# A change to a kernel

A Trainium2 kernel in raw Bass. Each change is traced through the code before it is run; then its result is given, and at the end why.

## The inputs

From the reference program:

~~~python
D_MODEL = 1024
BATCH = 1
SEQ = 1024
DEPTH = 1
HEAD_DIM = 64
FOX_HEADS = 8
FOX_WIDTH = FOX_HEADS * HEAD_DIM
MLSTM_HEADS = 8
MLSTM_QK_DIM = 32
MLSTM_V_DIM = 64
MLSTM_QK_WIDTH = MLSTM_HEADS * MLSTM_QK_DIM
MLSTM_V_WIDTH = MLSTM_HEADS * MLSTM_V_DIM
MIX_WIDTH = FOX_WIDTH + MLSTM_V_WIDTH
CONV_WIDTH = 4
FOX_BLOCK = 128
MLSTM_CHUNK = 64
SPLIT_WIDTHS = (FOX_WIDTH, FOX_WIDTH, FOX_WIDTH, FOX_HEADS,
                MLSTM_QK_WIDTH, MLSTM_QK_WIDTH, MLSTM_V_WIDTH,
                MLSTM_HEADS, MLSTM_HEADS, MLSTM_V_WIDTH)
IN_PROJ_WIDTH = sum(SPLIT_WIDTHS)
N_EXPERTS = 32
TOP_K = 4
D_EXPERT = D_MODEL
SWIGLU_ALPHA = 1.702
SWIGLU_LIMIT = 7.0
MOE_BLOCK = 128
NORM_EPS = 1e-5
kernel_name = "hymba_fox_mlstm_moe_layer"
_drawn_inputs = setup_inputs
def setup_inputs(seed: int = 0) -> dict:
    key = jax.random.key(seed)
    ks = jax.random.split(key, 20)
    n = jax.random.normal
    L = DEPTH
    return {
        "x": n(ks[0], (BATCH, SEQ, D_MODEL), jnp.float32),
        "attn_norm_w": 1.0 + 0.02 * n(ks[1], (L, D_MODEL), jnp.float32),
        "w_in": n(ks[2], (L, D_MODEL, IN_PROJ_WIDTH), jnp.float32) * D_MODEL ** -0.5,
        "fox_f_bias": 3.0 + 0.5 * n(ks[3], (L, FOX_HEADS), jnp.float32),
        "fox_q_norm_w": 1.0 + 0.02 * n(ks[4], (L, HEAD_DIM), jnp.float32),
        "fox_k_norm_w": 1.0 + 0.02 * n(ks[5], (L, HEAD_DIM), jnp.float32),
        "fox_out_norm_w": 1.0 + 0.02 * n(ks[6], (L, FOX_WIDTH), jnp.float32),
        "mlstm_conv_w": 0.5 * n(ks[7], (L, CONV_WIDTH, 2 * MLSTM_QK_WIDTH), jnp.float32),
        "mlstm_i_bias": 0.1 * n(ks[8], (L, MLSTM_HEADS), jnp.float32),
        "mlstm_f_bias": 3.0 + 0.5 * n(ks[9], (L, MLSTM_HEADS), jnp.float32),
        "mlstm_out_norm_w": 1.0 + 0.02 * n(ks[10], (L, MLSTM_V_WIDTH), jnp.float32),
        "w_out": n(ks[11], (L, MIX_WIDTH, D_MODEL), jnp.float32) * MIX_WIDTH ** -0.5,
        "moe_norm_w": 1.0 + 0.02 * n(ks[12], (L, D_MODEL), jnp.float32),
        "router_w": n(ks[13], (L, D_MODEL, N_EXPERTS), jnp.float32) * D_MODEL ** -0.5,
        "router_b": 0.01 * n(ks[14], (L, N_EXPERTS), jnp.float32),
        "expert_w_gate_up": n(ks[15], (L, N_EXPERTS, D_MODEL, 2 * D_EXPERT), jnp.float32) * D_MODEL ** -0.5,
        "expert_b_gate_up": 0.01 * n(ks[16], (L, N_EXPERTS, 2 * D_EXPERT), jnp.float32),
        "expert_w_down": n(ks[17], (L, N_EXPERTS, D_EXPERT, D_MODEL), jnp.float32) * D_EXPERT ** -0.5,
        "expert_b_down": 0.01 * n(ks[18], (L, N_EXPERTS, D_MODEL), jnp.float32),
    }
def setup_inputs(seed=0):
    import zlib
    import numpy as np
    out = dict(_drawn_inputs(seed))
    spreads = {}
    factors = {'mlstm_i_bias': 8.0, 'expert_b_gate_up': 8.0, 'expert_b_down': 8.0}
    for name, (base, spread) in spreads.items():
        noise = np.random.default_rng([zlib.crc32(name.encode()), seed]).standard_normal(out[name].shape)
        drawn = base * np.exp(spread * noise) if base else spread * noise
        out[name] = __import__('jax').numpy.asarray(drawn.astype(out[name].dtype))
    for name, factor in factors.items():
        out[name] = (out[name] * factor).astype(out[name].dtype)
    return out
~~~

## The kernel

This version passes the check below. Parts that the changes do not touch are left out, as marked.

~~~python
import math
import concourse.bass as bass
from concourse import mybir
P = 128
D = 1024
S = 1024
TT = S // P
KT = D // P
H = 8
HD = 64
QK = 32
AUG = HD + 2
SC = 2 * HD
VA = HD + 1
NE = 32
TOPK = 4
CH = 512
# ... lines 18 to 28 left out
GU = 4
HC = CH // 2
C_FQ, C_FK, C_FV, C_FF, C_MQ, C_MV, C_MI, C_MF, C_MO = 0, 512, 1024, 1536, 1544, 2056, 2568, 2576, 2584
def layer_kernel(nc, A, out):
# ... lines 33 to 36 left out
    KB = 1024
    A_X = base
    A_W = A_X + 64 * KB
    A_RAW = A_W + 64 * KB
    A_E = A_RAW + 48 * KB
    class Region:
        def __init__(self, at, size):
            self.at, self.end = at, at + size
        def take(self, name, shape, dt=f32):
            n = 4
            for d in shape[1:]:
                n *= d
            t = nc.alloc_sbuf_tensor_at(name, shape, dt, offset=self.at)
            self.at += (n + 63) // 64 * 64
            assert self.at <= self.end, name
            return t
    rx = Region(A_X, 64 * KB)
    XH = rx.take("XH", [P, KT, S], f32r)
# ... lines 55 to 62 stand in the diff
    RAW = Region(A_RAW, 48 * KB).take("RAW", [P, 3, KT, CH])
    left = nc.sbuf_usable_end - A_E
    ext = Region(A_E, left)
    ident = ext.take("ident", [P, P])
    A_CONST = ext.at
    ones = ext.take("ones", [P, P])
    before = ext.take("before", [P, P])
    causal = ext.take("causal", [P, P])
# ... lines 71 to 84 left out
    MY = Region(A_RAW, 16 * KB).take("MY", [P, TT, CH])
# ... lines 86 to 99 left out
    r1c = Region(A_RAW + 32 * KB, 16 * KB)
    wb1 = r1c.take("wb1", [P, D])
    GH = r1c.take("GH", [P, KT, P], f32r)
# ... lines 103 to 108 stand in the diff
    kw = r2d.take("kw", [P, 2 * P])
    ysq = num.rearrange("p h c -> p (h c)")[:, 0:CH]
    cneg = Region(A_RAW, 4 * KB).take("cneg", [P, S], f32r)
# ... lines 112 to 131 left out
    ps = [bank_pairs[i // 2][:, (i % 2) * CH:(i % 2 + 1) * CH] for i in range(8)]
# ... lines 133 to 135 left out
        return nc.dram_tensor(name, shape, dt, kind="Internal").ap()
    dQ, dK, dC = dram("dQ", [S, 2 * CH]), dram("dK", [S, 2 * CH]), dram("dC", [2, H, S])
    dV, dMV, dMO = dram("dV", [S, CH]), dram("dMV", [S, CH]), dram("dMO", [S, CH])
# ... lines 139 to 148 left out
    def sem(name):
        held.append(nc.alloc_semaphore(name))
        return held[-1]
# ... lines 152 to 156 left out
    def tok(t):
        return slice(t * P, (t + 1) * P)
    def bc(ap, shape):
        return ap.broadcast_to(shape)
# ... lines 161 to 166 left out
        def link(ins):
            n[0] += 1
            ins.then_inc(s, 1)
            eng.wait_ge(s, n[0])
# ... lines 171 to 174 left out
    def transposes_of(pe, t, src, s_free, s_done):
        if t >= 2:
            pe.wait_ge(s_free, t - 1)
# ... lines 178 to 182 left out
    def hi_of(act, t, s_done, s_hi, to):
        act.wait_ge(s_done, t + 1)
        for g in range(2):
            ins = act.activation(to[:, 4 * g:4 * g + 4, tok(t)], ps[2 * (t % 2) + g][:].rearrange("p (k c) -> p k c", k=4), ACT.Copy)
        ins.then_inc(s_hi, 1)
    def lo_of(dve, t, s_hi, s_done, hi, lo):
        dve.wait_ge(s_hi, t + 1)
        for g in range(2):
            ins = dve.tensor_tensor(lo[:, 4 * g:4 * g + 4, tok(t)], ps[2 * (t % 2) + g][:].rearrange("p (k c) -> p k c", k=4),
                                    hi[:, 4 * g:4 * g + 4, tok(t)].bitcast(f32), ALU.subtract)
        ins.then_inc(s_done, 1)
    KINDS = ("mv", "qk", "mo", "q", "k", "v")
# ... lines 195 to 208 stand in the diff
    def slot(h):
        p = h - STEP0
        return (p // SLOTS_A_STEP, p % SLOTS_A_STEP) if p >= 0 else (None, p)
    AFTER = range(2 * NL, STEP0 + (TT + 1) * SLOTS_A_STEP)
    def stage12():
        s_x = [sem(f"s1_x{t}") for t in range(TT)]
        s_c, s_zero, s_gw, s_qkw = sem("s1_const"), sem("s1_zero"), sem("s1_gatew"), sem("s1_qkw")
        s_wb = sem("s1_wb")
        s_ss, s_rstd, s_xn, s_tp, s_hi, s_hT = (sem("s1_" + n) for n in ("ss", "rstd", "xn", "tp", "hi", "hT"))
        s_ghi, s_g = sem("s1_ghi"), sem("s1_g")
        s_raw = [sem(f"s1_raw{q}") for q in range(4)]
        s_whi, s_w, s_wused = sem("s1_whi"), sem("s1_w"), sem("s1_wused")
        s_out = sem("s1_out")
        s_free = {"dve": sem("s1_freed_dve"), "act": sem("s1_freed_act")}
# ... lines 223 to 228 stand in the diff
        s_u, s_cw, s_v, s_ow, s_mo = s2("u"), s2("convw"), [s2("v0"), s2("v1")], s2("outw"), [s2("mo0"), s2("mo1")]
        s_qzero, s_qz, s_uz, s_sel, s_init = s2("qzero"), s2("qz"), s2("uz"), s2("sel"), s2("init")
        s_cv, s_sg, s_qk, s_kt, s_ktok = s2("conv"), s2("sig"), s2("qkt"), s2("kt"), s2("ktok")
# ... lines 232 to 236 left out
        def staged_wait(eng, i):
            if i >= SR:
                if STAGED[i - SR] in NORMED:
                    eng.wait_ge(s_lq, NORMED[STAGED[i - SR]] + 1)
                else:
                    stored(eng, STAGED[i - SR])
        def stored(eng, x):
            i = STAGE_OF[x]
            eng.wait_ge(s_sent[i % SR], 16 * len([y for y in STAGED[i % SR:i + 1:SR] if y not in NORMED]))
        with nc.Block() as block:
            @block.sync
            def _(sp):
# ... lines 249 to 251 left out
                def store(x):
                    kind, j = x
                    i = STAGE_OF[x]
                    if kind in ("q", "k"):
                        sp.wait_ge(s_lq, NORMED[x] + 1)
                        sp.dma_start((dQ if kind == "q" else dK)[tok(j), :], parts[:].bitcast(f32).rearrange("p h a d -> p (h a d)")).then_inc(s_hsent, 16)
                        return
                    sp.wait_ge(s_free["act"], FREED[OUT_OF[x]][1])
                    to = {"v": dV, "mv": dMV, "mo": dMO}[kind]
                    sp.dma_start(to[tok(j), :], stage[:, i % SR].rearrange("p h c -> p (h c)")).then_inc(s_sent[i % SR], 16)
# ... lines 262 to 272 left out
                def piece(t, s):
                    if t is None:
# ... lines 275 to 281 left out
                        if s == -1:
                            sp.wait_ge(s_cn, 2)
                            sp.dma_start(dC[0], cneg[0:H].bitcast(f32)).then_inc(s_dC, 16)
                            sp.dma_start(dC[1], cneg2[0:H].bitcast(f32)).then_inc(s_dC, 16)
# ... lines 286 to 290 left out
                    elif t < TT:
# ... lines 292 to 295 left out
                        if s == 4:
                            if t >= 2:
# ... lines 298 to 303 stand in the diff
                    sp.dma_start(xin[:, t], x2[tok(t), :]).then_inc(s_x[t], 16)
                    if t <= 4:
                        q = t - 1
                        sp.dma_start(RW[:, 2 * q:2 * q + 2], w_in[:, 2 * q:2 * q + 2, COLS[0]:COLS[0] + CH]).then_inc(s_raw[q], 16)
                sp.wait_ge(s_zero, 1)
# ... lines 309 to 316 left out
                for j in range(TT):
                    if j == 1:
                        sp.wait_ge(s_w, 4)
                        weights(1)
                    store(("mv", j))
                sp.wait_ge(s_w, 8)
                weights(2)
                for u in range(NL):
                    n, j = LATE[u]
                    if j == 1 and n + 1 < len(KINDS):
                        sp.wait_ge(s_w, 4 * (n + 1))
                        weights(n + 1)
# ... lines 329 to 340 stand in the diff
            def _(pool):
                link = chain(pool, "s1_pool")
                pool.memset(ident[:], 0.0)
# ... lines 344 to 410 left out
                def piece(t, s):
                    if t is None:
                        if s == -2:
                            exponents(0)
                        return
                    if s == 5 and t + 1 < TT:
                        exponents(t + 1)
                    if s == 1 and t < TT:
                        weigh_keys(t)
# ... lines 420 to 426 stand in the diff
                    if last in NORMED:
                        scale(last)
                    piece(*slot(2 * u + 1))
# ... lines 430 to 432 left out
            def _(act):
                link = chain(act, "s1_act")
                def split_hi(n, q):
                    act.wait_ge(s_raw[q], 16 * (n + 1))
                    if n >= 1:
                        if q < 3:
                            act.wait_ge(s_wused, 3 * (n - 1) + q + 1)
                        else:
                            act.wait_ge(s_out, OUT_OF[KINDS[n - 1], TT - 1] + 1)
                    act.activation(WH1[:, 2 * q:2 * q + 2], RW[:, 2 * q:2 * q + 2], ACT.Copy).then_inc(s_whi, 1)
# ... lines 443 to 467 left out
                def piece(t, s):
# ... lines 469 to 512 left out
                for j in range(TT):
# ... lines 514 to 520 left out
                    act.activation(U[:, j // 2, 3 + (j % 2) * CH:3 + (j % 2 + 1) * CH], ps[4 + o % RING][:], ACT.Copy).then_inc(s_free["act"], 1)
# ... lines 522 to 524 left out
                act.activation(cneg[0:H], R[0:H], ACT.Copy, scale=-1.0).then_inc(s_cn, 1)
                for b in range(2):
                    act.wait_ge(s_tr, b + 1)
                    act.activation(TR[:, 4 * b:4 * b + 4, :].rearrange("p t c -> p (t c)"), ps[b][:], ACT.Copy).then_inc(s_e, 1)
                sigmoid(2)
                sigmoid(3)
                def rounded(x):
# ... lines 532 to 534 left out
                        act.wait_ge(s_dM, 16)
                        act.wait_ge(s_cn, 2)
# ... lines 537 to 548 stand in the diff
                            split_hi(n + 1, 2 * hf)
                            split_hi(n + 1, 2 * hf + 1)
                    if kind in ("q", "k"):
                        o = OUT_OF[kind, j]
                        act.wait_ge(s_out, o + 1)
                        i = NORMED[kind, j]
                        if i >= 1:
# ... lines 556 to 561 stand in the diff
            @block.vector
            def _(dve):
                link = chain(dve, "s1_dve")
                def split_lo(n, q):
                    dve.wait_ge(s_whi, 4 * n + q + 1)
                    ks = slice(2 * q, 2 * q + 2)
                    dve.tensor_tensor(WL1[:, ks], RW[:, ks], WH1[:, ks].bitcast(f32), ALU.subtract).then_inc(s_w, 1)
                def conv(c):
                    dve.wait_ge(s_u_freed, FREED[OUT_OF["qk", 2 * c + 1]][1])
# ... lines 571 to 627 left out
                def piece(t, s):
                    if t is None:
                        return
                    if t < TT:
                        if s == 2:
                            from_before(t)
                            weigh(t)
                        if s == 4:
                            numerator(t)
                        if s == 5:
                            state(t)
                        if s == 6:
                            quotient(t)
                    if s == 3 and t >= 1:
                        squares(t - 1)
# ... lines 643 to 702 left out
                dve.scalar_tensor_tensor(out=cneg2[0:H], in0=R[0:H], scalar=-1.0, in1=cneg[0:H].bitcast(f32), op0=ALU.mult, op1=ALU.subtract).then_inc(s_cn, 1)
# ... lines 704 to 706 left out
                dve.tensor_tensor(ex[:, 0], MB[:, 0:TT], TR[:, :, 64:64 + H], ALU.subtract)
                dve.tensor_tensor(ex[:, 1], TR[:, :, 32:32 + H], MB[:, 1:], ALU.subtract)
                dve.tensor_tensor(ex[:, 2], MB[:, 0:TT], MB[:, 1:], ALU.subtract)
# ... lines 710 to 716 stand in the diff
                            normed(last)
# ... lines 718 to 724 stand in the diff
                        sums(x)
                for h in AFTER:
                    piece(*slot(h))
            @block.tensor
            def _(pe):
                def group(x, between=None):
                    kind, j = x
                    o = OUT_OF[x]
                    n = KINDS.index(kind)
                    if o >= RING:
                        e, c = FREED[o - RING]
                        pe.wait_ge(s_free[e], c)
                    b = ps[4 + o % RING]
                    for k in range(KT):
                        if between is not None and k % 4 == 0:
                            between(k // 4)
                        if j == 0 and k % 2 == 0:
                            pe.wait_ge(s_w, 4 * n + k // 2 + 1)
                        if kind == "qk":
                            c, cols = tok(j // 2), slice((j % 2) * CH, (j % 2 + 1) * CH)
                            last = mm3(pe, b[:], WH1[:, k, c], WL1[:, k, c], XH[:, k, cols], XL[:, k, cols], k == 0, k == KT - 1)
                        else:
                            last = mm3(pe, b[:], XH[:, k, tok(j)], XL[:, k, tok(j)], WH1[:, k], WL1[:, k], k == 0, k == KT - 1)
                        if j == TT - 1 and k in (1, 3, 5):
                            last.then_inc(s_wused, 1)
                    last.then_inc(s_out, 1)
# ... lines 751 to 753 left out
                def keys(t):
                    if t == 0:
                        pe.wait_ge(s_e, 2)
                        pe.wait_ge(s_exin, 1)
                        pe.wait_ge(s_qk, 4)
                        pe.wait_ge(s_init, 1)
                    else:
                        pe.wait_ge(s_C, t)
                    for g in range(2):
                        last = pe.transpose(ps[2 + g][:, CH - P:CH], QKT[:, 2 + g, tok(t)], ident[:])
                    last.then_inc(s_kt, 1)
# ... lines 765 to 789 left out
                def piece(t, s):
                    if t is None:
                        if s == -4:
                            pe.wait_ge(s_R, 1)
                            for b in range(2):
                                for i in range(4):
                                    last = pe.transpose(ps[b][:, i * P:(i + 1) * P], R[:, tok(4 * b + i)], ident[:])
                                last.then_inc(s_tr, 1)
                        if s == -3:
                            pe.wait_ge(s_e, 2)
                            pe.matmul(ps[2][:, 0:TT * H], last_row[:], TR[:, :, 64:64 + H], start=True, stop=True).then_inc(s_mb, 1)
                    elif t < TT:
                        if s == 1:
                            keys(t)
                        if s == 2:
                            from_state(t)
                            scores(t)
                        if s == 4:
                            from_chunk(t)
                        if s == 5:
                            update(t)
# ... lines 811 to 819 left out
                for g in range(2):
                    o = OUT_OF["g", g]
                    e, c = FREED[o - RING]
                    pe.wait_ge(s_free[e], c)
                    cols = slice(g * CH, (g + 1) * CH)
                    for k in range(KT):
                        last = mm3(pe, ps[4 + o % RING][:], GH[:, k], GL[:, k], XH[:, k, cols], XL[:, k, cols], k == 0, k == KT - 1)
# ... lines 827 to 838 stand in the diff
    r3r = Region(A_RAW + 32 * KB, 16 * KB)
    qks = [r3r.take("qks0", [P, 2, H, 2, HD]), Region(A_RAW + 24 * KB, 8 * KB).take("qks1", [P, 2, H, 2, HD])]
    OE = r3r.take("OE", [P, 2, CH])
# ... lines 842 to 844 left out
    r3e = Region(E0, left - (E0 - A_E))
    VT = r3e.take("VT", [P, TT, H, VA])
    hots = Region(r3e.at, 4 * KB).take("hots", [P, H, P])
    PR = r3e.take("PR", [P, 2, CH])
# ... lines 849 to 857 stand in the diff
    zeros = r3e.take("zeros", [P, 2 * P])
    NMX = TT * H
# ... lines 860 to 871 left out
        return (5 + k, u % 7 // 2) if u < 21 and u % 7 % 2 == 0 else None
    def rows_after(u):
# ... lines 874 to 883 stand in the diff
    for u_ in range(NU):
        if prepared_after(u_):
            TURNS.append(("prep", *prepared_after(u_)))
# ... lines 887 to 891 left out
    TURN_OF = {x: n for n, x in enumerate(TURNS)}
    BY_ACT = {x: n for n, x in enumerate(x for x in TURNS if x[0] != "out")}
    s_wr = [[nc.alloc_semaphore(f"s4_raw{c}{q}") for q in range(4)] for c in range(2)]
    def load_out_weights(sp):
# ... lines 896 to 905 stand in the diff
        s_whi = s3("whi")
        s_oe, s_o, s_sq, s_fsum, s_mix = s3("oe"), s3("o"), s3("sq"), s3("fsum"), s3("mix")
        with nc.Block() as block:
# ... lines 909 to 939 stand in the diff
                sp.wait_ge(s_filled, 16 * (SLOTS // P - S * TOPK // P))
# ... lines 941 to 955 stand in the diff
                    pool.tensor_copy(KA[0:HD, 4 * g:4 * g + 4, tok(t)], KB_[0:HD, 4 * g:4 * g + 4, tok(t)]).then_inc(s_ka, 1)
                def head(n):
                    return MIX[:, 4 * (n // H):4 * (n // H) + 4, (n % H) * HD:(n % H + 1) * HD]
# ... lines 959 to 963 left out
                def finish(n):
# ... lines 965 to 967 left out
                    link(inv_root(pool, link, fsum[:, n % 2], fsum[:, n % 2], HD))
# ... lines 969 to 982 stand in the diff
                        keys(*x)
                    n = turned_after(u)
                    if n is not None:
# ... lines 986 to 992 left out
            def _(act):
                def prepared(t, i):
                    n = TURN_OF["prep", t, i]
                    act.wait_ge(s_T, n + 1)
# ... lines 997 to 1012 stand in the diff
                    act.wait_ge(s_S, u + 1)
# ... lines 1014 to 1016 left out
                def out_of(n):
                    act.wait_ge(s_pv, [u for u in LASTS if LASTS[u] == n][0] + 1)
                    if n >= 2:
# ... lines 1020 to 1030 stand in the diff
                rows(3)
                exponent(0)
                for u in range(NU):
# ... lines 1034 to 1042 left out
                    if q is not None:
                        act.wait_ge(s_wr[0][q], 16)
                        act.activation(WH[:, 0, 2 * q:2 * q + 2], WRAW[0][:, 2 * q:2 * q + 2], ACT.Copy).then_inc(s_whi, 1)
                out_of(NHEAD - 1)
            @block.vector
            def _(dve):
                link = chain(dve, "s3_dve")
                def queries(t, i):
                    g = i % 2
                    dve.wait_ge(s_ta, BY_ACT["prep", t, i] + 1)
                    dve.tensor_copy(QA[0:HD, t // 4, 4 * g:4 * g + 4, tok(t % 4)], QB[HD:P, t // 4, 4 * g:4 * g + 4, tok(t % 4)]).then_inc(s_qa, 1)
                def biggest(t, h):
                    v = t * H + h
                    dve.wait_ge(s_mx, v + 1)
                    if t >= 2 and h == 0:
                        dve.wait_ge(s_mcol, t - 1)
                    s_in = ps[v % 2][:, 0:(t + 1) * P] if t < 4 else pair(0, (t + 1) * P)
                    dve.tensor_reduce(nmax[:, t % 2, h:h + 1], s_in, X, ALU.max, negate=True).then_inc(s_nmax, 1)
                    if h == H - 1:
                        dve.wait_ge(s_nmax, v + 1)
                        if t >= 2:
# ... lines 1064 to 1070 stand in the diff
                    b = ps[6 + k % 2][:, 0:4 * VA].rearrange("p (t c) -> p t c", t=4)
                    link(dve.reciprocal(rl[:, n % 2], b[:, :, HD]))
                    dve.tensor_tensor(MIX[:, 4 * (n // H):4 * (n // H) + 4, (n % H) * HD:(n % H + 1) * HD], b[:, :, 0:HD],
                                      bc(rl[:, n % 2].unsqueeze(2), [P, 4, HD]), ALU.mult).then_inc(s_o, 1)
                def sums(n):
                    dve.wait_ge(s_sq, n + 1)
# ... lines 1077 to 1092 stand in the diff
                    x = prepared_after(u)
                    if x and x[1] >= 2:
                        queries(*x)
# ... lines 1096 to 1107 left out
            def _(pe):
                def free_turn(n):
                    if n >= 2:
                        x = TURNS[n - 2]
                        if x in BY_ACT:
                            pe.wait_ge(s_ta, BY_ACT[x] + 1)
                        else:
# ... lines 1115 to 1124 stand in the diff
                    v = t * H + h
                    if t < 4 and v >= 2:
# ... lines 1127 to 1146 stand in the diff
                    n = CH - c0
                    if u >= 2:
# ... lines 1149 to 1154 stand in the diff
                    if j >= 4 * s:
                        last = pe.matmul(o[:, 0:P], identR[:], causTR[:], start=False, stop=True)
                    last.then_inc(s_S, 1)
                def values(u):
# ... lines 1159 to 1166 stand in the diff
                    pe.matmul(ps[4 + n % 2][0:VA, c0:CH], VT[:, j, h], PR[:, u % 2, 0:CH - c0], start=j == 0, stop=j == 4 * s + 3).then_inc(s_pv, 1)
                def turn_out(n):
                    k = TURN_OF["out", n]
                    pe.wait_ge(s_oe, n + 1)
                    free_turn(k)
                    for t in range(4):
# ... lines 1173 to 1187 stand in the diff
                rows(3)
                scores(0)
# ... lines 1190 to 1290 left out
    HK = KT // 2
    TOP = ALPHA * LIMIT / (1.0 + math.exp(-ALPHA * LIMIT))
    s_raw = [nc.alloc_semaphore(f"s6_raw{i}") for i in range(3)]
    s_hi, s_w = nc.alloc_semaphore("s6_hi"), nc.alloc_semaphore("s6_w")
    s_ic, s_xg = nc.alloc_semaphore("s6_ic"), [nc.alloc_semaphore(f"s6_xg{h}") for h in range(2)]
    def load(sp, c, e):
        for g in range(2):
            if c < GU:
                dst = RAW[:, c % 3, :, g * HC:(g + 1) * HC]
                src = w_gu[bass.ds(e, 1), :, :, g * D + c * HC:g * D + (c + 1) * HC]
            else:
                dst = RAW[:, c % 3, g * HK:(g + 1) * HK]
                src = w_dn[bass.ds(e, 1), :, g * HK:(g + 1) * HK, (c - GU) * CH:(c - GU + 1) * CH]
# ... lines 1304 to 1321 left out
    def stage4():
# ... lines 1323 to 1327 left out
        s_whi, s_wlo, s_out, s_x1, s_ss, s_rs, s_h2, s_T, s_h2T, s_l, s_lg = (s4(n) for n in ("hi", "w", "out", "x1d", "ss", "rs", "h2", "T", "h2T", "l", "lg"))
# ... lines 1329 to 1331 left out
        s_it, s_one, s_sel, s_rank, s_one_r, s_tok_r, s_one_u, s_list, s_e = (s5(n) for n in ("iota", "ones", "sel", "rank", "one_r", "tok_r", "one_u", "list", "exp"))
# ... lines 1333 to 1335 left out
        with nc.Block() as block:
# ... lines 1337 to 1560 left out
            def _(pe):
                def mixed(t):
                    if t >= 1:
                        pe.wait_ge(s_mlo, t)
                    for k in range(KT):
                        src = MIX[:, t, k * P:(k + 1) * P] if k < 4 else MY[:, t, (k - 4) * P:(k - 3) * P]
# ... lines 1567 to 2072 left out
~~~

## The check

Each version is built for the chip and then run in the instruction-level simulator with its race detector on. The run must end, and the outputs must be finite and agree with the reference within bounds. A version can fail by a data race, a semaphore race, a deadlock, NaN or inf, wrong values, a read of memory that it has not written, or a refusal by the build. The simulator fills memory that was never written with NaN and refuses most reads of bytes that still belong to an earlier tile. The race detector takes semaphore waits and drains, with what follows from them, as order. Queue order serves between TensorE's matmuls and transposes, except in the row-tile case below; on another engine it does not order a compute instruction's write after an earlier compute instruction's read, whatever the distance. It also counts as data races, when nothing orders them, two engines on one PSUM bank and 32-partition quadrant, reads included; two matmuls from different row tiles of one tiling mode into one bank and quadrant; and two Pool instructions in which different Q7 cores both read or both write the same 16 partitions, the cores being counted from each operand's start partition. A wait on an engine's compute instruction covers its earlier compute instructions. Most reads of SBUF or PSUM bytes last written under another tensor's name are refused, padding included.

## Change 1, to the kernel above

~~~diff
--- before.py
+++ after.py
@@ -55,8 +55,10 @@
     XL = rx.take("XL", [P, KT, S], f32r)
     r1w = Region(A_W, 48 * KB)
     WH1 = r1w.take("WH1", [P, KT, CH], f32r)
+    RW = r1w.take("RW", [P, KT, CH])
     WL1 = r1w.take("WL1", [P, KT, CH], f32r)
-    RW = r1w.take("RW", [P, KT, CH])
+    QRAW = Region(A_W + 16 * KB, 12 * KB).take("QRAW", [P, 3, H, 2, HD])
+    KRAW = [Region(A_W + 28 * KB, 4 * KB).take("KRAW0", [P, H, 2, HD])]
     rw = Region(A_W, 64 * KB)
     WH = rw.take("WH", [P, 2, KT, CH], f32r)
     WL = rw.take("WL", [P, 2, KT, CH], f32r)
@@ -103,6 +105,12 @@
     GL = r1c.take("GL", [P, KT, P], f32r)
     R = r1c.take("R", [P, S])
     parts = Region(A_RAW + 44 * KB, 4 * KB).take("parts", [P, H, 2, HD], f32r)
+    KRAW.append(Region(A_RAW + 44 * KB, 4 * KB).take("KRAW1", [P, H, 2, HD]))
+    r3x = Region(A_X, 128 * KB)
+    KA = r3x.take("KA", [P, H, S], f32r)
+    KB_ = r3x.take("KB", [P, H, S], f32r)
+    CROW, MROW, STK = HD, HD + 2, HD + 2 + 2 * H
+    EARLY = 5
     r2d = Region(A_RAW + 32 * KB + 64, 12 * KB - 64)
     MBC = r2d.take("MBC", [P, 2, H, P])
     num = r2d.take("num", [P, H, VA])
@@ -195,14 +203,23 @@
     COLS = (C_MV, C_MQ, C_MO, C_FQ, C_FK, C_FV)
     LATE = [(n, j) for n in range(2, len(KINDS)) for j in range(TT)]
     NL = len(LATE)
-    OUTS = [("mv", j) for j in range(TT)] + [("g", 0), ("g", 1)] + [("qk", j) for j in range(TT)] + [(KINDS[n], j) for n, j in LATE]
+    def late(u):
+        return (KINDS[LATE[u][0]], LATE[u][1])
+    def early_keys(u):
+        kind, j = late(u)
+        return j - 2 if kind == "v" and 2 <= j < EARLY + 2 else None
+    OUTS = [("mv", j) for j in range(TT)] + [("g", 0), ("g", 1)] + [("qk", j) for j in range(TT)]
+    for u in range(NL):
+        if early_keys(u) is not None:
+            OUTS += [("kt", (early_keys(u), g)) for g in range(2)]
+        OUTS.append(late(u))
     OUT_OF = {x: i for i, x in enumerate(OUTS)}
-    READER = {"g": "dve", "q": "dve", "k": "dve", "v": "act", "mv": "act", "qk": "act", "mo": "act"}
+    READER = {"kt": "act", "g": "dve", "q": "dve", "k": "dve", "v": "act", "mv": "act", "qk": "act", "mo": "act"}
     RING = 4
     FREED = []
     for i, (kind, _) in enumerate(OUTS):
         FREED.append((READER[kind], len([x for x in OUTS[:i + 1] if READER[x[0]] == READER[kind]])))
-    STAGED = [x for x in OUTS if x[0] not in ("g", "qk")]
+    STAGED = [x for x in OUTS if x[0] not in ("g", "qk", "kt")]
     STAGE_OF = {x: i for i, x in enumerate(STAGED)}
     NORMED = {x: i for i, x in enumerate(x for x in OUTS if x[0] in ("q", "k"))}
     STEP0, SLOTS_A_STEP = 4, 7
@@ -223,6 +240,7 @@
         s_sq, s_ssq, s_rsq = sem("s1_sq"), sem("s1_ssq"), sem("s1_rsq")
         s_hq, s_lq, s_hsent, s_cn, s_dC = (sem("s1_" + n) for n in ("hq", "lq", "hsent", "cneg", "dC"))
         s_scaled, s_sent = sem("s1_scaled"), [sem(f"s1_sent{i}") for i in range(SR)]
+        s_kraw, s_qraw, s_kaug = [sem("s1_kraw0"), sem("s1_kraw1")], sem("s1_qraw"), sem("s1_kaug")
         s_e, s_ln, s_tr, s_R = (sem("s1_" + n) for n in ("e", "ln", "tr", "R"))
         def s2(n):
             return sem("s2_" + n)
@@ -298,6 +316,30 @@
                                 sp.wait_ge(s_mow, t - 1)
                             stored(sp, ("mo", t))
                             sp.dma_start(MOS[:, t % 2], dMO[tok(t), :]).then_inc(s_mo[t % 2], 16)
+                def raw_keys(t):
+                    if t == 1:
+                        sp.wait_ge(s_hsent, 16 * len(NORMED))
+                    if t >= 2:
+                        sp.wait_ge(s_out, OUT_OF["kt", (t - 2, 1)] + 1)
+                    sp.dma_start(KRAW[t % 2][:].rearrange("p h a d -> p (h a d)"), dK[tok(t), :]).then_inc(s_kraw[t % 2], 16)
+                def raw_rows(j):
+                    if j == 0:
+                        sp.wait_ge(s_w, 4 * len(KINDS))
+                        sp.wait_ge(s_hsent, 16 * (TT + 1))
+                        raw_keys(0)
+                        for t in range(3):
+                            sp.dma_start(QRAW[:, t].rearrange("p h a d -> p (h a d)"), dQ[tok(t), :]).then_inc(s_qraw, 16)
+                    if j == 1:
+                        raw_keys(1)
+                    if 3 <= j < EARLY + 1:
+                        raw_keys(j - 1)
+                    if 3 <= j < EARLY + 3:
+                        t = j - 3
+                        sp.wait_ge(s_free["act"], FREED[OUT_OF["kt", (t, 1)]][1])
+                        sp.dma_start(KA[0:HD, :, tok(t)].bitcast(f32), KB_[0:HD, :, tok(t)].bitcast(f32)).then_inc(s_kaug, 16)
+                    if j == 4:
+                        sp.wait_ge(s_out, OUT_OF["v", 3] + 1)
+                        sp.dma_start(KA[CROW:CROW + 2, :, 0:CH].bitcast(f32), dC[:, :, 0:CH]).then_inc(s_kaug, 16)
                 sp.dma_start(xin[:, 0], x2[tok(0), :]).then_inc(s_x[0], 16)
                 sp.dma_start(wb1[:], A["attn_norm_w"][0].partition_broadcast(P)).then_inc(s_wb, 16)
                 for t in range(1, TT):
@@ -329,12 +371,15 @@
                     for h in (2 * u, 2 * u + 1):
                         piece(*slot(h))
                     if u >= 2:
-                        store(OUTS[OUT_OF["mo", 0] + u - 2])
-                store(OUTS[-2])
-                store(OUTS[-1])
+                        store(late(u - 2))
+                    if KINDS[n] == "v":
+                        raw_rows(j)
+                store(late(NL - 2))
+                store(late(NL - 1))
                 for h in AFTER:
                     piece(*slot(h))
-                sp.wait_ge(s_hsent, 16 * len(NORMED))
+                sp.wait_ge(s_qraw, 48)
+                sp.wait_ge(s_kaug, 16 * (EARLY + 1))
                 for i in range(SR):
                     sp.wait_ge(s_sent[i], 16 * len([y for y in STAGED[i::SR] if y not in NORMED]))
             @block.gpsimd
@@ -420,7 +465,7 @@
                     if s == 4 and t >= 1:
                         finish(t - 1)
                 for u in range(NL):
-                    last = OUTS[OUT_OF["mo", 0] + u - 1] if u >= 1 else None
+                    last = late(u - 1) if u >= 1 else None
                     if last in NORMED:
                         root(last)
                     piece(*slot(2 * u))
@@ -537,12 +582,17 @@
                     else:
                         act.wait_ge(s_hsent, 16 * i)
                     act.activation(parts[:, :, 0 if x[0] == "k" else 1], stage[:, STAGE_OF[x] % SR], ACT.Copy).then_inc(s_hq, 1)
+                def keys_out(t):
+                    for g in range(2):
+                        o = OUT_OF["kt", (t, g)]
+                        act.wait_ge(s_out, o + 1)
+                        act.activation(KB_[:, 4 * g:4 * g + 4, tok(t)], ps[4 + o % RING][:].rearrange("p (h c) -> p h c", h=4), ACT.Copy).then_inc(s_free["act"], 1)
                 for u in range(NL):
                     n, j = LATE[u]
                     kind = KINDS[n]
                     for hf in range(2):
                         piece(*slot(2 * u + hf))
-                        before_last = OUTS[OUT_OF["mo", 0] + u - 2]
+                        before_last = late(u - 2) if u >= 2 else None
                         if hf == 1 and before_last in NORMED:
                             rounded(before_last)
                         if j == TT - 1 and n + 1 < len(KINDS):
@@ -556,6 +606,8 @@
                             act.wait_ge(s_ssq, i)
                         act.activation(sq[:], ps[4 + o % RING][:], ACT.Square).then_inc(s_sq, 1)
                     else:
+                        if early_keys(u) is not None:
+                            keys_out(early_keys(u))
                         evict((kind, j), ACT.Sigmoid if kind == "mo" else ACT.Copy)
                 for h in AFTER:
                     piece(*slot(h))
@@ -710,7 +762,7 @@
                 dve.tensor_scalar(ex[:, 3], TR[:, :, 96:96 + H], -1.0, None, ALU.mult).then_inc(s_exin, 1)
                 for u in range(NL):
                     n, j = LATE[u]
-                    x, last = (KINDS[n], j), OUTS[OUT_OF["mo", 0] + u - 1]
+                    x, last = (KINDS[n], j), late(u - 1) if u >= 1 else None
                     for hf in range(2):
                         piece(*slot(2 * u + hf))
                         if hf == 0 and last in NORMED:
@@ -718,7 +770,7 @@
                         if j == TT - 1 and n + 1 < len(KINDS):
                             split_lo(n + 1, 2 * hf)
                             split_lo(n + 1, 2 * hf + 1)
-                    before_last = OUTS[OUT_OF["mo", 0] + u - 2]
+                    before_last = late(u - 2) if u >= 2 else None
                     if before_last in NORMED:
                         rest(before_last)
                     if x in NORMED:
@@ -827,12 +879,21 @@
                     last.then_inc(s_out, 1)
                 for j in range(TT):
                     group(("qk", j))
+                def turn_keys(t):
+                    pe.wait_ge(s_kraw[t % 2], 16 * (t // 2 + 1))
+                    for g in range(2):
+                        o = OUT_OF["kt", (t, g)]
+                        e, c = FREED[o - RING]
+                        pe.wait_ge(s_free[e], c)
+                        for i in range(4):
+                            last = pe.transpose(ps[4 + o % RING][:, i * P:(i + 1) * P], KRAW[t % 2][:, 4 * g + i].rearrange("p a d -> p (a d)"), ident[:])
+                        last.then_inc(s_out, 1)
+                def inside(u, hf):
+                    piece(*slot(2 * u + hf))
+                    if hf == 1 and early_keys(u) is not None:
+                        turn_keys(early_keys(u))
                 for u in range(NL):
-                    n, j = LATE[u]
-                    group((KINDS[n], j), lambda hf: piece(*slot(2 * u + hf)))
-    r3x = Region(A_X, 128 * KB)
-    KA = r3x.take("KA", [P, H, S], f32r)
-    KB_ = r3x.take("KB", [P, H, S], f32r)
+                    group(late(u), lambda hf: inside(u, hf))
     QA = r3x.take("QA", [P, 2, H, CH], f32r)
     QB = r3x.take("QB", [P, 2, H, CH], f32r)
     MIX = Region(A_RAW + 16 * KB, 16 * KB).take("MIX", [P, TT, CH])
@@ -849,9 +910,7 @@
     identR = r3e.take("identR", [P, P], f32r)
     causR = r3e.take("causR", [P, P], f32r)
     causTR = r3e.take("causTR", [P, P], f32r)
-    MROW, CROW = HD, HD + 2 * H
-    STK = CROW + 2
-    mcol = r3e.take("mcol", [P, 2, CROW], f32r)
+    mcol = r3e.take("mcol", [P, 2, STK], f32r)
     nmax = r3e.take("nmax", [P, 2, H])
     rl = r3e.take("rl", [P, 2, 4])
     fsum = r3e.take("fsum", [P, 2, 4])
@@ -874,10 +933,10 @@
         return 4 + u // 7 - 1 if u in (8, 15, 22, 29) else None
     def turned_after(u):
         return LASTS.get(u - 2)
-    TURNS = [("prep", t, i) for t in range(2) for i in range(4)]
+    TURNS = [("prep", t, i) for t in range(2) for i in (2, 3)]
     for t_ in range(4):
         if t_ + 2 <= 4:
-            TURNS.extend(("prep", t_ + 2, i) for i in range(4))
+            TURNS.extend(("prep", t_ + 2, i) for i in (2, 3))
         if t_ >= 1:
             TURNS.append(("rows", t_ - 1))
     TURNS.append(("rows", 3))
@@ -896,10 +955,13 @@
         for c in range(2):
             for q in range(4):
                 sp.dma_start(WRAW[c][:, 2 * q:2 * q + 2], w_out[:, 2 * q:2 * q + 2, c * CH:(c + 1) * CH]).then_inc(s_wr[c][q], 16)
+    def vin(t):
+        return qks[t % 4 // 2][:, 0, 4 * (t % 2):4 * (t % 2) + 4].rearrange("p h a d -> p (h a d)")
     def stage3():
         def s3(n):
             return sem("s3_" + n)
-        s_ld, s_vl = [[s3(f"ld{i}{b}") for b in range(2)] for i in range(2)], [s3("vl0"), s3("vl1")]
+        s_ld, s_vl = [[s3(f"ld{i}{b}") for b in range(2)] for i in range(2)], [s3(f"vl{b}") for b in range(4)]
+        s_one = s3("one")
         s_fw, s_aug, s_const, s_hots, s_zero, s_filled, s_vt = (s3(n) for n in ("outw", "aug", "const", "hots", "zero", "filled", "vt"))
         s_T, s_ta, s_ka, s_qa = s3("T"), s3("turn_act"), s3("ka"), s3("qa")
         s_mx, s_nmax, s_mcol, s_S, s_P, s_pv = s3("mx"), s3("nmax"), s3("mcol"), s3("S"), s3("P"), s3("pv")
@@ -909,31 +971,30 @@
             @block.sync
             def _(sp):
                 def tile(t):
-                    for i, src in ((0, dK), (1, dQ)):
-                        if t >= 2:
-                            sp.wait_ge(s_T, TURN_OF["prep", t - 2, 2 * i + 1] + 1)
+                    for i, src in ((1, dQ), (0, dK)):
+                        if i == 0 and t < EARLY:
+                            continue
+                        if i == 0 and t == EARLY:
+                            sp.wait_ge(s_vt, TT)
+                        if t >= 5:
+                            sp.wait_ge(s_T, TURN_OF["prep", t - 2, 2 * i + 1 if t >= EARLY + 2 else 3] + 1)
                         sp.dma_start(qks[t % 2][:, i].rearrange("p h a d -> p (h a d)"), src[tok(t), :]).then_inc(s_ld[i][t % 2], 16)
-                tile(0)
-                for a in range(2):
-                    sp.dma_start(KA[CROW + a:CROW + a + 1].bitcast(f32).rearrange("p h s -> p (h s)"), dC[a:a + 1].rearrange("a h s -> a (h s)")).then_inc(s_aug, 16)
-                sp.dma_start(QA[CROW:CROW + 2].bitcast(f32).rearrange("p s h (r c) -> p (s h r) c", c=P), bc(ones[CROW:CROW + 2].unsqueeze(1), [2, 16 * H // 2, P])).then_inc(s_aug, 16)
-                tile(1)
-                sp.wait_ge(s_zero, 1)
-                sp.dma_start(QA[MROW:CROW].bitcast(f32).rearrange("p s h (r c) -> p (s h r) c", c=2 * P), bc(zeros[MROW:CROW].unsqueeze(1), [2 * H, 4 * H, 2 * P])).then_inc(s_aug, 16)
+                tile(3)
+                tile(4)
+                sp.dma_start(KA[CROW:CROW + 2, :, CH:S].bitcast(f32), dC[:, :, CH:S]).then_inc(s_aug, 16)
                 sp.wait_ge(s_hots, 1)
                 for h in range(H):
-                    sp.dma_start(KA[MROW:CROW, h].bitcast(f32).rearrange("p (r c) -> p r c", c=P), bc(hots[MROW:CROW, h].unsqueeze(1), [2 * H, TT, P])).then_inc(s_aug, 16)
+                    sp.dma_start(KA[MROW:STK, h].bitcast(f32).rearrange("p (r c) -> p r c", c=P), bc(hots[MROW:STK, h].unsqueeze(1), [2 * H, TT, P])).then_inc(s_aug, 16)
                 for t in range(TT):
-                    if t % 2 == 0 and t // 2 + 2 < TT:
-                        if t >= 2:
-                            tile(t // 2 + 1)
-                    if t >= 2:
-                        sp.wait_ge(s_vt, t - 1)
-                    sp.dma_start(OE[:, t % 2], dV[tok(t), :]).then_inc(s_vl[t % 2], 16)
+                    if t >= 4:
+                        sp.wait_ge(s_vt, t - 3)
+                    sp.dma_start(vin(t), dV[tok(t), :]).then_inc(s_vl[t % 4], 16)
                 sp.dma_start(fw[:], A["fox_out_norm_w"][0].partition_broadcast(P)).then_inc(s_fw, 16)
                 for t in range(5, TT):
                     tile(t)
                 for b in range(S * TOPK // P, SLOTS // P):
+                    if b == S * TOPK // P:
+                        sp.wait_ge(s_zero, 1)
                     sp.dma_start(dY[b * P:(b + 1) * P, :].rearrange("p (a c) -> p a c", a=4), bc(zeros[:].unsqueeze(1), [P, 4, 2 * P])).then_inc(s_filled, 16)
                 sp.wait_ge(s_S, UNIT_OF[1, H // 2, 0])
                 load_out_weights(sp)
@@ -941,15 +1002,15 @@
             @block.gpsimd
             def _(pool):
                 link = chain(pool, "s3_pool")
-                pool.memset(zeros[:], 0.0).then_inc(s_zero, 1)
+                pool.tensor_copy(causR[:], causal[:])
+                pool.tensor_copy(identR[:], ident[:]).then_inc(s_const, 1)
                 link(pool.memset(hots[:], 0.0))
                 for at in (MROW, MROW + H):
                     link(pool.affine_select(out=hots[:], in_=hots[:], compare_op=ALU.not_equal, fill=1.0,
                                             base=-at, pattern=[[-1, H], [0, P]], channel_multiplier=1))
                 pool.sem_inc(s_hots, 1)
-                pool.tensor_copy(identR[:], ident[:])
-                pool.tensor_copy(causR[:], causal[:])
                 pool.tensor_copy(causTR[:], causalT[:]).then_inc(s_const, 1)
+                pool.memset(zeros[:], 0.0).then_inc(s_zero, 1)
                 pool.memset(VT[:, :, :, HD:VA], 1.0)
                 def keys(t, g):
                     pool.wait_ge(s_ta, BY_ACT["prep", t, g] + 1)
@@ -969,14 +1030,10 @@
                     link(pool.tensor_tensor(head(n), head(n), bc(fsum[:, n % 2].unsqueeze(2), [P, 4, HD]), ALU.mult))
                     pool.tensor_tensor(head(n), head(n), bc(fw[:, (n % H) * HD:(n % H + 1) * HD].unsqueeze(1), [P, 4, HD]), ALU.mult).then_inc(s_mix, 1)
                 def values_in(t):
-                    pool.wait_ge(s_vl[t % 2], 16 * (t // 2 + 1))
-                    pool.tensor_copy(VT[:, t, :, 0:HD], OE[:, t % 2].rearrange("p (h d) -> p h d", h=H)).then_inc(s_vt, 1)
-                for t in range(5):
-                    for g in range(2):
-                        keys(t, g)
-                    if t < TT // 2:
-                        values_in(2 * t)
-                        values_in(2 * t + 1)
+                    pool.wait_ge(s_vl[t % 4], 16 * (t // 4 + 1))
+                    pool.tensor_copy(VT[:, t, :, 0:HD], vin(t).rearrange("p (h d) -> p h d", h=H)).then_inc(s_vt, 1)
+                for t in range(TT):
+                    values_in(t)
                 for u in range(NU):
                     x = prepared_after(u)
                     if x and x[1] < 2:
@@ -997,16 +1054,16 @@
                     g = i % 2
                     src = ps[6 + n % 2][:].rearrange("p (h c) -> p h c", h=4)
                     if i < 2:
-                        dst = KB_[:, 4 * g:4 * g + 4, tok(t)]
-                    else:
-                        dst = QB[:, t // 4, 4 * g:4 * g + 4, tok(t % 4)]
-                    act.activation(dst, src, ACT.Copy).then_inc(s_ta, 1)
+                        act.activation(KB_[:, 4 * g:4 * g + 4, tok(t)], src, ACT.Copy).then_inc(s_ta, 1)
+                        return
+                    ins = act.activation(QB[:, t // 4, 4 * g:4 * g + 4, tok(t % 4)], src, ACT.Copy)
+                    if t < 4:
+                        ins = act.activation(QA[0:HD, t // 4, 4 * g:4 * g + 4, tok(t % 4)], src[HD:P], ACT.Copy)
+                    ins.then_inc(s_ta, 1)
                 def rows(t):
                     n = TURN_OF["rows", t]
                     act.wait_ge(s_T, n + 1)
-                    if t == 0:
-                        act.wait_ge(s_aug, 16 * (4 + H))
-                    act.activation(QA[MROW:CROW, t // 4, :, tok(t % 4)], bc(ps[6 + n % 2][MROW:CROW, 0:P].unsqueeze(1), [2 * H, H, P]), ACT.Copy).then_inc(s_ta, 1)
+                    act.activation(QA[CROW:STK, t // 4, :, tok(t % 4)], bc(ps[6 + n % 2][CROW:STK, 0:P].unsqueeze(1), [STK - CROW, H, P]), ACT.Copy).then_inc(s_ta, 1)
                 def exponent(u):
                     s, h, j = UNITS[u]
                     n = CH - P * max(0, j - 4 * s)
@@ -1020,11 +1077,11 @@
                         act.wait_ge(s_T, TURN_OF["out", n - 2] + 1)
                     act.activation(OE[0:VA, n % 2], ps[4 + n % 2][0:VA], ACT.Copy).then_inc(s_oe, 1)
                 for t in range(2):
-                    for i in range(4):
+                    for i in (2, 3):
                         prepared(t, i)
                 for t in range(4):
                     if t + 2 <= 4:
-                        for i in range(4):
+                        for i in (2, 3):
                             prepared(t + 2, i)
                     if t >= 1:
                         rows(t - 1)
@@ -1064,7 +1121,7 @@
                             dve.wait_ge(s_T, TURN_OF["rows", t - 2] + 1)
                         m = mcol[:, t % 2, MROW:MROW + H]
                         link(dve.tensor_copy(m, nmax[:, t % 2]))
-                        dve.tensor_tensor(mcol[:, t % 2, MROW + H:CROW], nmax[:, t % 2], m.bitcast(f32), ALU.subtract).then_inc(s_mcol, 1)
+                        dve.tensor_tensor(mcol[:, t % 2, MROW + H:STK], nmax[:, t % 2], m.bitcast(f32), ALU.subtract).then_inc(s_mcol, 1)
                 def outputs(n):
                     k = TURN_OF["out", n]
                     dve.wait_ge(s_T, k + 1)
@@ -1077,16 +1134,15 @@
                     if n >= 2:
                         dve.wait_ge(s_mix, n - 1)
                     dve.tensor_reduce(fsum[:, n % 2], sq4[:, n % 2], X, ALU.add).then_inc(s_fsum, 1)
+                dve.memset(QA[CROW:CROW + 2, 0].bitcast(f32), 1.0).then_inc(s_one, 1)
                 link(dve.memset(mcol[:].bitcast(f32), 0.0))
-                for t in range(2):
-                    for i in (2, 3):
-                        queries(t, i)
+                link(dve.memset(mcol[:, :, CROW:CROW + 2].bitcast(f32), 1.0))
                 for t in range(4):
                     for h in range(H):
                         biggest(t, h)
-                    if t + 2 <= 4:
-                        for i in (2, 3):
-                            queries(t + 2, i)
+                for i in (2, 3):
+                    queries(4, i)
+                dve.memset(QA[CROW:CROW + 2, 1].bitcast(f32), 1.0).then_inc(s_one, 1)
                 for u in range(NU):
                     for v in maxima_after(u):
                         biggest(4 + v // H, v % H)
@@ -1115,10 +1171,12 @@
                             pe.wait_ge(s_o, x[1] + 1)
                 def prepare(t, i):
                     n = TURN_OF["prep", t, i]
-                    pe.wait_ge(s_ld[i // 2][t % 2], 16 * (t // 2 + 1))
+                    if t >= 3:
+                        pe.wait_ge(s_ld[i // 2][t % 2], 16 * ((t - (3 if i >= 2 else EARLY)) // 2 + 1))
                     free_turn(n)
                     for h in range(4):
-                        src = qks[t % 2][:, i // 2, 4 * (i % 2) + h].rearrange("p a d -> p (a d)")
+                        raw = qks[t % 2][:, i // 2] if t >= 3 else QRAW[:, t]
+                        src = raw[:, 4 * (i % 2) + h].rearrange("p a d -> p (a d)")
                         last = pe.transpose(ps[6 + n % 2][:, h * P:(h + 1) * P], src, ident[:])
                     last.then_inc(s_T, 1)
                 def maximum(t, h):
@@ -1127,20 +1185,26 @@
                         pe.wait_ge(s_nmax, v - 1)
                     if t >= 4:
                         pe.wait_ge(s_nmax, v)
+                    if t == 4 and h == 0:
+                        pe.wait_ge(s_one, 2)
                     if h % 4 == 0:
-                        pe.wait_ge(s_ka, 2 * t + h // 4 + 1)
-                        pe.wait_ge(s_qa, 2 * t + h // 4 + 1)
-                    q = QA[0:STK, t // 4, h, tok(t % 4)]
+                        if t >= EARLY:
+                            pe.wait_ge(s_ka, 2 * (t - EARLY) + h // 4 + 1)
+                        if t >= 4:
+                            pe.wait_ge(s_qa, 2 * (t - 4) + h // 4 + 1)
+                        else:
+                            pe.wait_ge(s_ta, BY_ACT["prep", t, 2 + h // 4] + 1)
+                    q = QA[0:MROW, t // 4, h, tok(t % 4)]
                     for g in range(t // 4 + 1):
                         n = min((t + 1) * P - g * CH, CH)
                         o = ps[v % 2] if t < 4 else ps[g]
-                        pe.matmul(o[:, 0:n], q, KA[0:STK, h, g * CH:g * CH + n], start=True, stop=g < t // 4)
+                        pe.matmul(o[:, 0:n], q, KA[0:MROW, h, g * CH:g * CH + n], start=True, stop=g < t // 4)
                     pe.matmul(o[:, n - P:n], identR[:], causR[:], start=False, stop=True).then_inc(s_mx, 1)
                 def rows(t):
                     n = TURN_OF["rows", t]
                     pe.wait_ge(s_mcol, t + 1)
                     free_turn(n)
-                    pe.transpose(ps[6 + n % 2][0:CROW, 0:P], mcol[:, t % 2].bitcast(f32), ident[:]).then_inc(s_T, 1)
+                    pe.transpose(ps[6 + n % 2][0:STK, 0:P], mcol[:, t % 2].bitcast(f32), ident[:]).then_inc(s_T, 1)
                 def scores(u):
                     s, h, j = UNITS[u]
                     c0 = P * max(0, j - 4 * s)
@@ -1149,6 +1213,9 @@
                         pe.wait_ge(s_P, u - 1)
                     if h == 0 and j == 0:
                         pe.wait_ge(s_ta, BY_ACT["rows", 4 * s + 3] + 1)
+                    if u == 0:
+                        pe.wait_ge(s_aug, 16 * (1 + H))
+                        pe.wait_ge(s_const, 2)
                     o = ps[2 + u % 2][:, 0:n]
                     pe.matmul(o, KA[0:STK, h, tok(j)], QA[0:STK, s, h, c0:CH], start=True, stop=False)
                     last = pe.matmul(o, KB_[:, h, tok(j)], QB[:, s, h, c0:CH], start=False, stop=j < 4 * s)
@@ -1159,8 +1226,8 @@
                     s, h, j = UNITS[u]
                     c0 = P * max(0, j - 4 * s)
                     n = s * H + h
-                    if u == 0:
-                        pe.wait_ge(s_vt, TT)
+                    if h == 0:
+                        pe.wait_ge(s_vt, j + 1)
                     if j == 0 and n >= 2:
                         pe.wait_ge(s_oe, n - 1)
                     pe.wait_ge(s_P, u + 1)
@@ -1173,15 +1240,15 @@
                         last = pe.transpose(ps[6 + k % 2][:, t * VA:(t + 1) * VA], OE[0:VA, n % 2, tok(t)], ident[0:VA, 0:VA])
                     last.then_inc(s_T, 1)
                 for t in range(2):
-                    for i in range(4):
+                    for i in (2, 3):
                         prepare(t, i)
                 pe.wait_ge(s_const, 1)
-                pe.wait_ge(s_aug, 16 * (4 + H))
+                pe.wait_ge(s_one, 1)
                 for t in range(4):
                     for h in range(H):
                         maximum(t, h)
                     if t + 2 <= 4:
-                        for i in range(4):
+                        for i in (2, 3):
                             prepare(t + 2, i)
                     if t >= 1:
                         rows(t - 1)
~~~

### Trace

1. Hunks in the diff's order.
 - RW moves to `A_W`+16K and WL1 to +32K. New QRAW (12 KB) and KRAW0 (4 KB) lie over RW.
 - KRAW1 lies over `parts`. KA and KB_ are allocated earlier. `CROW, MROW, STK` = 64, 66, 82.
 - OUTS gains ten "kt" entries, read by act. `late(u)` replaces index arithmetic.
 - New s_kraw, s_qraw, s_kaug.
 - SP gains `raw_keys` and `raw_rows`, and the end waits change.
 - pool, act, dve use `late`. act gains `keys_out`; PE gains `turn_keys`.
 - mcol is 82 wide. Prep turns for tiles 0..4 keep only i = 2, 3.
 - Stage 3: V goes through `vin` in the K halves of qks. Loads, `s_const`, `s_zero`, `s_one`, `s_aug`, row ranges and wait counts change.

2. Bytes. WH1, RW, WL1 are 8·512·4 = 16 KB each. QRAW is 3·1024·4 = 12288 bytes, ending at +28K where KRAW0 takes 4096. KA covers XH's 32 KB exactly and KB_ covers XL's. QA covers `A_W`+0..32K, so QA slot 1 holds the QRAW and KRAW0 bytes. mcol grows from 640 to 704 padded bytes. Hidden regions over `A_W` cannot be checked.

3. Can the QRAW or KRAW0 loads hit a live RW? At v, j=0, SP does `sp.wait_ge(s_w, 4 * len(KINDS))` = 24. That is the last `split_lo` of weights 5, each following its `split_hi` through `s_whi`. Both RW readers are done, and no weights load follows.

4. Do those loads read finished DRAM rows? SP waits `s_hsent` for 16·9 = 144: q0..q7 and k0. By u=24 SP has issued up to k6, 15 DMAs on one semaphore, so partial counts matter. `rounded` has `act.wait_ge(s_hsent, 16 * i)` before rewriting `parts`, and each store waits `s_lq`, so only one such DMA is ever in flight. 144 cannot be met by mixed increments. At j=1 the wait is 256, after k7's store, so KRAW1 may overwrite `parts`.

5. Is XH or XL still read when KA or KB_ is written? KB_[:, h, tok(t)] is the same bytes as XL[:, k, tok(t)]. Key tile t is turned inside group v, j=t+2; `keys_out` waits for `s_out` of that turn, and PE completes in order, so group v t has finished. Groups j ≥ t+2 read other columns. The KA copy waits `s_free["act"]` for (t,1). The dC rows for columns 0..511 wait for v3. First t=0 at j=2, middle t=2 at j=4, last t=4 at j=6, copied at j=7. No live column is touched.

6. Ring banks. Let k7 sit at x: v0 x+1, v1 x+2, kt0 x+3 and x+4, v2 x+5, kt1 x+6 and x+7, v3 x+8. PE begins v2 first (its bank was v0's), then at k=4 writes the two kt banks, freed by k6 and k7. All three are different banks modulo 4, so v2's open sum survives. Completion increments come kt, kt, v, matching OUT_OF. act frees in the same order, matching FREED. v3 waits for kt(0,1), freed in act's previous iteration.

7. Can SP and PE wait on each other? PE u=26 needs KRAW0, sent at SP u=24. SP u=27 waits for kt(0,1) and act's free at u=26; its own pieces of u=27 go out earlier. SP u=28 waits for kt(1,1) and v3, both from PE u=27. KRAW0 t=2 is sent at SP u=27 for PE u=28; t=4 at SP u=29 for PE u=30. Each wait looks backward. `s_kaug` ends at 5+1 = 6 DMAs, equal to `16 * (EARLY + 1)`.

8. dC completion. Its stores increment `s_dC` around u=1, and the read is at u=28. The waits on `s_dC` are in left-out lines. cneg's bytes are reused by MY, so a wait is expected, but the printed lines do not show it; a small doubt stays.

9. Stage 3 rows. Engine accesses start at 64: memset `QA[CROW:CROW+2]` and act's `QA[CROW:STK]` with 18 partitions. Starts at 66 occur only in DMAs. `maximum` reads 0:66: 64 feature rows plus c times ones. `scores` reads 0:82, where mcol's columns 64 and 65 are 1.0 and columns 66..81 hold the maxima, matched by hots at MROW and MROW+8. The products agree with the old order.

10. Is QRAW read after QA slot 1 is overwritten? Slot 1 is first written by `queries(4, 2)`, which waits for act's copy of prep (4,2), which follows PE's prep 2. The second ones memset comes later on dve, and PE's `s_one` ≥ 2 guards maximum(4). Slot 0 is over WH1 and meets no reader. act's rows(0) overwrites ones only after PE waited `s_one` and finished maximum(0).

11. Counts. Q tiles 3,4,5,6,7 give (t-3)//2+1 = 1,1,2,2,3. K tiles 5,6,7 give 1,1,2. `s_ka` 2(t-5)+… and `s_qa` 2(t-4)+… match their first producers. V uses four slots and four semaphores, with `s_vt` ≥ t-3 for reuse. K tile 5 waits for `s_vt` = 8, covering both K halves. Tile 7 waits for preps (5,3) and (5,1). All consistent.

12. hots shares bytes with PR. PR is first written by exponent(0), after scores(0), which waits `s_aug` ≥ 16·9: one dC DMA and eight hots DMAs. `values` waits `s_vt` ≥ j+1 at h=0, and later heads follow. The ones column of VT precedes the copies on pool, and the wait covers it. identR and causR precede `s_const` 1; causTR gives 2, awaited in scores(0). KA columns 512.. are read only after that `s_aug` wait. The removed `s_aug` wait in act's rows(0) guarded a DMA that is gone.

13. Weighing. No fault was found in the printed lines. The riskiest access is act's write of KB_ over XL during the v groups, closed by `act.wait_ge(s_out, o + 1)` together with PE order and the two-tile lag. Residual doubts are the unseen `s_dC` wait, hidden overlays and 64 bytes of space. The forecast is a pass.

Verdict before the run: it passes the check (chance of passing: 82 in 100).

### Result

The version passed the check. It also gave the right result on a Trainium2 chip.

## Why change 1 passed

A near version failed with a data race:

~~~text
RaceCondition: Single-core race (core 0)
WRITE(OE_119) without proper synchronization with prior op READ(OE_119) which is Pool instruction #160, but this WRITE is only synchronized with Pool instructions through #159.
Prior Instruction I-3625 :  PL TensorCopy wait:S[s3_vl0]>=64 out=[dt.float32@VT_122_set+3120:[[4160, 128], [65, 8], [1, 64]]] in=[dt.float32@OE_119_set:[[1024, 128], [1, 512]]]  update:S[s3_vt]++1
Current Instruction I-3876 : ACT Activation wait:S[s3_pv]>=4 out=[dt.float32@OE_119_set:[[1024, 65], [1, 512]]] in=[dt.float32@banks4_5_set:[[1024, 65], [1, 512]], 0, 1, 0] func=ActivationFunctionType.Copy  update:S[s3_oe]++1
~~~

From that version to this one:

~~~diff
--- before.py
+++ after.py
@@ -956,8 +956,10 @@
             for q in range(4):
                 sp.dma_start(WRAW[c][:, 2 * q:2 * q + 2], w_out[:, 2 * q:2 * q + 2, c * CH:(c + 1) * CH]).then_inc(s_wr[c][q], 16)
+    def vin(t):
+        return qks[t % 4 // 2][:, 0, 4 * (t % 2):4 * (t % 2) + 4].rearrange("p h a d -> p (h a d)")
     def stage3():
         def s3(n):
             return sem("s3_" + n)
-        s_ld, s_vl = [[s3(f"ld{i}{b}") for b in range(2)] for i in range(2)], [s3("vl0"), s3("vl1")]
+        s_ld, s_vl = [[s3(f"ld{i}{b}") for b in range(2)] for i in range(2)], [s3(f"vl{b}") for b in range(4)]
         s_one = s3("one")
         s_fw, s_aug, s_const, s_hots, s_zero, s_filled, s_vt = (s3(n) for n in ("outw", "aug", "const", "hots", "zero", "filled", "vt"))
@@ -970,7 +972,9 @@
             def _(sp):
                 def tile(t):
-                    for i, src in ((0, dK), (1, dQ)):
+                    for i, src in ((1, dQ), (0, dK)):
                         if i == 0 and t < EARLY:
                             continue
+                        if i == 0 and t == EARLY:
+                            sp.wait_ge(s_vt, TT)
                         if t >= 5:
                             sp.wait_ge(s_T, TURN_OF["prep", t - 2, 2 * i + 1 if t >= EARLY + 2 else 3] + 1)
@@ -983,7 +987,7 @@
                     sp.dma_start(KA[MROW:STK, h].bitcast(f32).rearrange("p (r c) -> p r c", c=P), bc(hots[MROW:STK, h].unsqueeze(1), [2 * H, TT, P])).then_inc(s_aug, 16)
                 for t in range(TT):
-                    if t >= 2:
-                        sp.wait_ge(s_vt, t - 1)
-                    sp.dma_start(OE[:, t % 2], dV[tok(t), :]).then_inc(s_vl[t % 2], 16)
+                    if t >= 4:
+                        sp.wait_ge(s_vt, t - 3)
+                    sp.dma_start(vin(t), dV[tok(t), :]).then_inc(s_vl[t % 4], 16)
                 sp.dma_start(fw[:], A["fox_out_norm_w"][0].partition_broadcast(P)).then_inc(s_fw, 16)
                 for t in range(5, TT):
@@ -1027,6 +1031,6 @@
                     pool.tensor_tensor(head(n), head(n), bc(fw[:, (n % H) * HD:(n % H + 1) * HD].unsqueeze(1), [P, 4, HD]), ALU.mult).then_inc(s_mix, 1)
                 def values_in(t):
-                    pool.wait_ge(s_vl[t % 2], 16 * (t // 2 + 1))
-                    pool.tensor_copy(VT[:, t, :, 0:HD], OE[:, t % 2].rearrange("p (h d) -> p h d", h=H)).then_inc(s_vt, 1)
+                    pool.wait_ge(s_vl[t % 4], 16 * (t // 4 + 1))
+                    pool.tensor_copy(VT[:, t, :, 0:HD], vin(t).rearrange("p (h d) -> p h d", h=H)).then_inc(s_vt, 1)
                 for t in range(TT):
                     values_in(t)
~~~

The easiest break is the V staging against act's `OE` writes. `values` now waits `s_vt` ≥ `j + 1` at `h == 0`, so head 0 with s=0 (j=0..3) proves only four Pool copies done, where the old `u == 0` wait proved all `TT`. `out_of(0)` then writes `OE[0:VA, 0]` after `s_pv` ≥ 4.

The near version staged V in `OE[:, t % 2]`. Its message names the copy with `s_vl0` ≥ 64 and `VT` offset 3120 = 6·520, so t=6, against act's write with `s_pv` ≥ 4. Act was ordered only through Pool #159; the read is #160. What carried the order beyond the fourth copy is not pinned by the printed lines.

Here `vin(t)` puts V in four K-half slots of `qks`, so act's `OE` write meets no V reader. Slot reuse waits `s_vt` ≥ `t - 3`, with one semaphore per slot. The next writer of those halves is K tile 5, behind `sp.wait_ge(s_vt, TT)`; tiles 6 and 7 follow on SP. K tiles 0 to 4 are skipped in `tile`, so nothing else loads there.

The deciding rule comes from the message and the check: a write after another engine's read needs a semaphore path covering that read.

The trace in hindsight. The forecast was right. Step 11 decided it: four V slots with four semaphores, reuse at `s_vt` ≥ t-3, and K tile 5 behind `s_vt` = 8. Step 12 noted the weaker `j + 1` wait but checked it only for `VT`, never for act's `OE` write, which is what broke the near version; that it is safe here follows from `vin` leaving `OE`. Step 13 ranked the KB_ over XL write as riskiest instead. The `s_dC` doubt in step 8 and the overlays and space in steps 2 and 13 rested on left-out lines; the passing run and the right chip result show no fault from them.

To carry over. When a wait for all copies is loosened to a per-item wait, check every later writer of the staging buffer those copies read, not only the reader of their output, since the old wait may have ordered both.
